# A change to a kernel

A Trainium2 kernel in raw Bass for eight cores. Each change is traced through the code before it is run; then its result is given, and at the end why.

## The inputs

From the reference program:

~~~python
D_MODEL = 1024
BATCH = 8
SEQ = 2048
DEPTH = 2
DEC_BATCH = 128
DEC_SEQ = 1
GM_HEADS = 4
GM_HEAD_DIM = D_MODEL // 8
GM_WIDTH = GM_HEADS * GM_HEAD_DIM
GM_CHUNK = 128
ML_HEADS = 4
ML_HEAD_DIM = D_MODEL // 8
ML_WIDTH = ML_HEADS * ML_HEAD_DIM
ML_CONV = 4
ML_CHUNK = 64
D_MIX = GM_WIDTH + ML_WIDTH
N_IN = 2 * GM_WIDTH + 2 * ML_WIDTH + 2 * ML_HEADS
MEM_TOKENS = 256
XA_HEADS = 4
XA_HEAD_DIM = D_MODEL // XA_HEADS
D_FF = 4 * D_MODEL
EPS = 1e-6
NEG = -1e30
def setup_inputs(seed: int = 0) -> dict:
    key = jax.random.key(seed)
    ks = iter(jax.random.split(key, 48))
    f32 = jnp.float32
    nrm = lambda shape, s: s * jax.random.normal(next(ks), shape, f32)
    gain = lambda shape: 1.0 + nrm(shape, 0.02)
    H, Dh = ML_HEADS, ML_HEAD_DIM
    return {
        "x_prompt": nrm((BATCH, SEQ, D_MODEL), 1.0),
        "x_sample": nrm((DEC_BATCH, DEC_SEQ, D_MODEL), 1.0),
        "mem_prompt": nrm((BATCH, MEM_TOKENS, D_MODEL), 1.0),
        "cache_mem_k": nrm((DEPTH, DEC_BATCH, MEM_TOKENS, XA_HEADS, XA_HEAD_DIM), 1.0),
        "cache_mem_v": nrm((DEPTH, DEC_BATCH, MEM_TOKENS, XA_HEADS, XA_HEAD_DIM), 1.0),
        "state_C": nrm((DEPTH, DEC_BATCH, H, Dh, Dh), 0.1),
        "state_n": nrm((DEPTH, DEC_BATCH, H, Dh), 0.1),
        "state_m": 2.0 + nrm((DEPTH, DEC_BATCH, H), 0.5),
        "state_conv": nrm((DEPTH, DEC_BATCH, ML_CONV - 1, ML_WIDTH), 1.0),
        "norm_mix_g": gain((DEPTH, D_MODEL)),
        "w_in": nrm((DEPTH, D_MODEL, N_IN), D_MODEL ** -0.5),
        "gm_v_norm_g": gain((DEPTH, GM_WIDTH)),
        "gm_ws": nrm((DEPTH, GM_HEADS, GM_CHUNK, GM_CHUNK), GM_CHUNK ** -0.5),
        "gm_bs": 1.0 + nrm((DEPTH, GM_HEADS, GM_CHUNK), 0.1),
        "ml_conv_w": nrm((DEPTH, ML_CONV, ML_WIDTH), 0.5),
        "ml_conv_b": nrm((DEPTH, ML_WIDTH), 0.01),
        "ml_wq": nrm((DEPTH, H, Dh, Dh), Dh ** -0.5),
        "ml_wk": nrm((DEPTH, H, Dh, Dh), Dh ** -0.5),
        "ml_wv": nrm((DEPTH, H, Dh, Dh), Dh ** -0.5),
        "ml_b_i": nrm((DEPTH, H), 0.1),
        "ml_b_f": jnp.linspace(3.0, 6.0, H, dtype=f32)[None, :] + nrm((DEPTH, H), 0.1),
        "ml_out_norm_g": gain((DEPTH, ML_WIDTH)),
        "ml_skip": 1.0 + nrm((DEPTH, ML_WIDTH), 0.1),
        "w_out": nrm((DEPTH, D_MIX, D_MODEL), D_MIX ** -0.5),
        "norm_mem_g": gain((DEPTH, D_MODEL)),
        "w_ck": nrm((DEPTH, D_MODEL, D_MODEL), D_MODEL ** -0.5),
        "w_cv": nrm((DEPTH, D_MODEL, D_MODEL), D_MODEL ** -0.5),
        "norm_xa_g": gain((DEPTH, D_MODEL)),
        "w_cq": nrm((DEPTH, D_MODEL, D_MODEL), D_MODEL ** -0.5),
        "w_co": nrm((DEPTH, D_MODEL, D_MODEL), D_MODEL ** -0.5),
        "norm_ffn_g": gain((DEPTH, D_MODEL)),
        "w_up": nrm((DEPTH, D_MODEL, D_FF), D_MODEL ** -0.5),
        "w_down": nrm((DEPTH, D_FF, D_MODEL), D_FF ** -0.5),
        "norm_f_g": gain((D_MODEL,)),
    }
~~~

## The kernel

This version passes the check below. Parts that the changes do not touch are left out, as marked.

~~~python
import math
from contextlib import ExitStack
import numpy as np
import concourse.bass as bass
import concourse.mybir as mybir
from concourse.bass_utils import run_bass_kernel_spmd
F32 = mybir.dt.float32
BF16 = mybir.dt.bfloat16
AF = mybir.ActivationFunctionType
ALU = mybir.AluOpType
AX = mybir.AxisListType
NCORES = 8
DEPTH = 2
D = 1024
NP = 2048
NS = 16
NT = NP // 128
MEM = 256
NIN = 2056
DFF = 4096
EPS = 1e-6
KS = 128.0 ** -0.5
SC = 1.0 / 16.0
GT = 2
GW = GT * 128
NG = NT // GT
R = NS
IN_SPECS = [
# ... lines 29 to 36 left out
    ("ml_out_norm_g", [DEPTH, 512]), ("ml_skip", [DEPTH, 512]), ("w_out", [DEPTH, D, D]),
    ("norm_mem_g", [DEPTH, D]), ("w_ck", [DEPTH, D, D]), ("w_cv", [DEPTH, D, D]),
    ("norm_xa_g", [DEPTH, D]), ("w_cq", [DEPTH, D, D]), ("w_co", [DEPTH, D, D]),
    ("norm_ffn_g", [DEPTH, D]), ("w_up", [DEPTH, D, DFF]), ("w_down", [DEPTH, DFF, D]),
    ("norm_f_g", [D]),
]
OUT_SPECS = [
    ("y_p", [NP, D]), ("y_s", [NS, D]), ("mk_o", [DEPTH, MEM, D]), ("mv_o", [DEPTH, MEM, D]),
    ("C_p", [DEPTH, 4, 128, 128]), ("n_p", [DEPTH, 4, 128]), ("m_p", [DEPTH, 4]), ("cv_p", [DEPTH, 3, 512]),
    ("C_s", [DEPTH, NS, 4, 128, 128]), ("n_s", [DEPTH, NS, 512]), ("m_s", [DEPTH, NS, 4]),
    ("cv_s", [DEPTH, NS, 3, 512]), ("gv_s", [DEPTH, NS, 512]),
]
RG, RX, RU, RV, RO, RM, RQ, RK, RKT, RE, RVV, RTOT = 0, 1, 3, 5, 7, 9, 11, 13, 15, 17, 18, 20
def merge(a, na, b, nb):
    ia = ib = 0
    while ia < na or ib < nb:
        if ib >= nb or (ia < na and ia * nb <= ib * na):
            next(a)
            ia += 1
        else:
            next(b)
            ib += 1
def lead(order, a, na, b, nb):
    for c in order:
        next(a if c == "a" else b)
    merge(a, na - order.count("a"), b, nb - order.count("b"))
def weave(a, na, b, nb):
    ia = ib = 0
    while ia < na or ib < nb:
        if ib >= nb or (ia < na and ia * nb <= ib * na):
            next(a)
            ia += 1
        else:
            next(b)
            ib += 1
        yield
class Steps:
    def __init__(self, sem, names):
        self.sem = sem
        self.names = {n: i + 1 for i, n in enumerate(names)}
        self.per = len(names)
        self.done = 0
    def at(self, l, name):
        return l * self.per + self.names[name]
    def inc(self, ins, l, name):
        self.done += 1
        assert self.done == self.at(l, name), name
        ins.then_inc(self.sem, 1)
def v4(ap, n=128):
    return ap.rearrange("p (h x) -> p h x", h=4)
def bc4(ap, r, n=128):
    return ap.unsqueeze(2).to_broadcast([r, 4, n])
def build_nc():
    nc = bass.Bass("TRN2", target_bir_lowering=False)
    I = {n: nc.dram_tensor(n, s, F32, kind="ExternalInput").ap() for n, s in IN_SPECS}
    O = {n: nc.dram_tensor(n, s, F32, kind="ExternalOutput").ap() for n, s in OUT_SPECS}
    with ExitStack() as top:
        def sem(name):
            return top.enter_context(nc.semaphore(name))
# ... lines 96 to 98 left out
        def sb(name, shape, dt, where=place):
            nbytes = int(np.prod(shape[1:])) * mybir.dt.size(dt)
            t = nc.alloc_sbuf_tensor_at(name, shape, dt, offset=where[0])
            where[0] += (nbytes + 31) // 32 * 32
            assert where[0] <= end, (name, where[0])
            return t
# ... lines 105 to 110 left out
        onesb = sb("onesb", [1, 128], BF16)
# ... lines 112 to 129 left out
        WsT = sb("WsT", [128, 4, 128], BF16, pl)
        bsr = sb("bsr", [1, 4, 128], BF16, pl)
# ... lines 132 to 136 left out
        hT = sb("hT", [128, 3, 8, GW], BF16, pl)
        uT_at = pl[0]
        uT = sb("uT", [128, 4, GW], BF16, pl)
        vtok = sb("vtok", [128, GT, 512], BF16, pl)
# ... lines 141 to 163 left out
        ST = sb("ST", [128, 4, 128], BF16, pl)
# ... lines 165 to 176 left out
        Gm = sb("G", [4, 4, GW], F32, pl)
# ... lines 178 to 260 left out
        KV = sb("KV", [128, 3, 2, D], F32, pl)
# ... lines 262 to 272 left out
        hqd = nc.dram_tensor("hqd", [DEPTH, R, D], F32, kind="Internal").ap()
# ... lines 274 to 283 left out
        PS = top.enter_context(nc.psum_tensor("PS", [128, 8, 512], F32))
        PT = PS[:, 7, :].bitcast(BF16).rearrange("p (a b x) -> p a b x", a=2, b=4)
        PF = [PS[:, 7 - i, :].bitcast(BF16)[:, 0:512].rearrange("p (b x) -> p b x", b=4) for i in range(2)]
        PSB = PS[:, 3:5, :].rearrange("p a (b x) -> p a b x", b=2)
        PSC = PS[:, 5:7, :].rearrange("p a (b x) -> p a b x", b=2)
        PH = PS[:, 3, :].bitcast(BF16).rearrange("p (a h x) -> p a h x", a=2, h=4)[:, 0]
# ... lines 290 to 302 left out
        s_wsm = sem("wqkv_loaded")
# ... lines 304 to 306 left out
        s_prepv = sem("mixer_prep_dve")
        s_prepp = sem("mixer_prep_pool")
        s_rfull = sem("ring_filled")
        s_rf = [sem("ring_emptied%d" % i) for i in range(2)]
# ... lines 311 to 313 left out
        s_vtok = sem("v_normed")
# ... lines 315 to 349 left out
        SPE = Steps(sem("sample_pe"), ["par", "tr", "qkv", "qT", "dec"]
                    + sum([["qC%d" % i] + ["kv%d" % (i // 2)] * (i % 2 == 0) for i in range(8)], []) + ["ym0", "ym1", "op0", "op1"])
        SACT = Steps(sem("sample_act"), ["uv", "th", "e0", "ln", "e1", "e3", "cxT", "qv", "k",
                                         "ym0", "ym1"])
        SPOOL = Steps(sem("sample_pool"), ["hz", "vr0", "vrs", "hr0", "hrs"])
        SDVE = Steps(sem("sample_dve"), ["mask", "hsum", "num0", "par", "pr0", "pr1", "cv", "cb", "gif", "fab", "ca0", "cab", "xmb", "cask",
# ... lines 356 to 383 left out
        APE = Steps(sem("sattn_pe"), ["hq0", "hq1", "sct", "pt"] + ["av%d" % s for s in range(R)] + ["atT", "co0", "co1"])
        AACT = Steps(sem("sattn_act"), ["hq0", "hq1", "exp", "att", "atT"])
        APOOL = Steps(sem("sattn_pool"), ["attz"])
        ADVE = Steps(sem("sattn_dve"), ["sc%d_%d" % (s, m) for s in range(R) for m in range(2)]
# ... lines 388 to 395 left out
        N_MIX, N_MIXS, N_MEM, N_ATTS, N_ATT, N_FFN, N_PER = 0, 16, 17, 19, 20, 36, 53
        def barrier(e, k):
            e.drain().then_inc(s_bar, 1)
            e.wait_ge(s_bar, 5 * k)
        def nslot(n, rows):
            t = n % N_PER - N_ATT
            return nsta[0:rows, t, :] if 0 <= t < 33 and n < DEPTH * N_PER else nst[0:rows, n % 8, :]
        SQ = list(range(4))
# ... lines 404 to 409 left out
        def sq_at(n):
            t = n % N_PER - N_ATT
            if n >= DEPTH * N_PER or not -1 <= t < 33:
                return n
            return n + 4 if t < 0 else n - 1 if t < 4 else n - t + SQ.index(t)
# ... lines 415 to 429 left out
        def pool_rstd(e, n, rows):
            ns = nslot(n, rows)
            e.wait_ge(s_ss, sq_at(n) + 1)
            e.tensor_scalar(out=ns[:, 1:2], in0=ns[:, 0:1], scalar1=1.0 / D, scalar2=EPS,
                            op0=ALU.mult, op1=ALU.add).then_inc(s_r0, 1)
            e.wait_ge(s_r0, sq_at(n) + 1)
            e.tensor_tensor(out=ns[:, 1:2], in0=ns[:, 1:2], in1=mhalf[0:rows, 0:1],
                            op=ALU.pow).then_inc(s_rs, 1)
        def dve_scale(e, n, xin, rows):
            e.wait_ge(s_rs, sq_at(n) + 1)
            e.scalar_tensor_tensor(out=hn[0:rows, n % 2, :], in0=xin, scalar=nslot(n, rows)[:, 1:2], in1=gbc[0:rows, :],
                                   op0=ALU.mult, op1=ALU.mult).then_inc(s_hn, 1)
        def pe_transpose(e, n, rows, halves=(0, 1)):
            e.wait_ge(s_hn, n + 1)
            for hf in halves:
                if 2 * n + hf > 0:
                    e.wait_ge(s_hT, 2 * n + hf)
                for kk in range(4):
                    k = hf * 4 + kk
                    ins = e.transpose(PT[:, hf, kk, 0:rows], hn[0:rows, n % 2, k * 128:(k + 1) * 128],
                                      identb[0:rows, 0:rows])
                ins.then_inc(s_hnT, 1)
        def act_copy_out(e, n, dst, rows, halves=(0, 1)):
            for hf in halves:
                e.wait_ge(s_hnT, 2 * n + hf + 1)
                e.activation(out=dst[:, hf * 4:(hf + 1) * 4, :], in_=PT[:, hf, :, 0:rows],
                             func=AF.Copy).then_inc(s_hT, 1)
        def ring(G, r):
            last = G % NG == NG - 1
            i = RTOT * G + 2 * (G // NG) + r + (2 if last and r >= RM else 0)
            return i % 2, i // 2, i + 1
        def ring_z(l, q):
            i = RTOT * (NG * l + NG - 1) + 2 * l + RM + q
            return i % 2, i // 2, i + 1
        G0, G1, G2, G3 = [Gm[:, i, :] for i in range(4)]
        def pe_prep(e, l):
            e.wait_ge(s_mixc, 160 * (l + 1))
            e.transpose(PS[:, 2, 0:28], pstage[0:28, :], identf[0:28, 0:28]).then_inc(s_prep, 1)
            e.wait_ge(s_prepp, l + 1)
            for h in range(4):
                ins = e.transpose(PS[:, 3, 128 * h:128 * (h + 1)], wsm[:, h, :], identf[:])
            ins.then_inc(s_prep, 1)
        def pe_mixN(e, l, g, j, halves=(0, 1)):
            pe_transpose(e, l * N_PER + N_MIX + GT * g + j, 128, halves)
        def pe_mixA(e, l, g):
            G = l * NG + g
            p = g % 2
            hx = hT[:, g % 3]
            def fill(r):
                b, k, full = ring(G, r)
                if k > 0:
                    e.wait_ge(s_rf[b], k)
                return PS[:, b, :]
            ps = fill(RG)
            e.wait_ge(s_hT, 2 * (l * N_PER + N_MIX + GT * g + GT))
            for k in range(8):
                if g == 0 and k == 0:
                    e.wait_ge(s_win["g"], 16 * (l + 1))
                for q in range(2):
                    ins = e.matmul(ps[32 * q:32 * q + 4, 0:GW], lhsT=Win[:, k, 2048 + 4 * q:2052 + 4 * q], rhs=hx[:, k, :],
                                   start=k == 0, stop=k == 7)
            ins.then_inc(s_rfull, 1)
            yield
            for r, c0 in ((RX, 1024), (RU, 0)):
                for c in range(2):
                    ps = fill(r + c)
                    if g == 0 and c == 0:
                        e.wait_ge(s_win["x" if r == RX else "u"], 16 * (l + 1))
                    for hh in range(2):
                        o = c0 + (2 * c + hh) * 128
                        for k in range(8):
                            ins = e.matmul(ps[:, hh * GW:(hh + 1) * GW], lhsT=Win[:, k, o:o + 128], rhs=hx[:, k, :],
                                           start=k == 0, stop=k == 7)
                    ins.then_inc(s_rfull, 1)
                    yield
            for j in range(GT):
# ... lines 506 to 508 left out
                for k in range(8):
                    ins = e.matmul(ps, lhsT=hx[:, k, j * 128:(j + 1) * 128], rhs=Win[:, k, 512:1024],
                                   start=k == 0, stop=k == 7)
                ins.then_inc(s_rfull, 1)
                yield
            for c in range(2):
# ... lines 515 to 517 left out
                for hh in range(2):
                    o = 1536 + (2 * c + hh) * 128
                    for k in range(8):
                        ins = e.matmul(ps[:, hh * GW:(hh + 1) * GW], lhsT=Win[:, k, o:o + 128], rhs=hx[:, k, :],
                                       start=k == 0, stop=k == 7)
                ins.then_inc(s_rfull, 1)
                if g == NG - 1:
                    pe_transpose(e, l * N_PER + N_MIXS, R, (c,))
                yield
            for j in range(GT):
                if g == NG - 1 and j == 1:
                    pe_smp_in(e, l)
                yield
            for c in range(2):
                ps = fill(RM + c)
                if c == 0:
                    e.wait_ge(s_vtok, GT * (G + 1))
                    if g == 0:
                        e.wait_ge(s_wsm, 64 * (l + 1))
                        e.wait_ge(s_prepv, 2 * (l + 1))
                e.matmul(ps, lhsT=onesb[0:1, 0:128], rhs=bsr[0:1, 2 * c:2 * c + 2, :].unsqueeze(2).to_broadcast([1, 2, GT, 128]),
                         start=True, stop=False)
                for hh in range(2):
                    h = 2 * c + hh
                    for j in range(GT):
                        o = hh * GW + j * 128
                        ins = e.matmul(ps[:, o:o + 128], lhsT=vtok[:, j, h * 128:(h + 1) * 128], rhs=WsT[:, h, :],
                                       start=False, stop=hh == 1 and j == GT - 1)
                ins.then_inc(s_rfull, 1)
                yield
            for r, w in ((RQ, wq), (RK, wk)):
                for c in range(2):
                    ps = fill(r + c)
                    e.wait_ge(s_ca, 2 * G + c + 1)
                    for hh in range(2):
                        h = 2 * c + hh
                        ins = e.matmul(ps[:, hh * GW:(hh + 1) * GW], lhsT=w[:, h, :], rhs=caT[p][:, h, :], start=True, stop=True)
                    ins.then_inc(s_rfull, 1)
                    yield
            for j in range(GT):
                sl = slice(j * 128, (j + 1) * 128)
                ps = fill(RKT + j)
                for h in range(4):
                    ins = e.matmul(ps[:, h * 128:(h + 1) * 128], lhsT=caT[p][:, h, sl], rhs=wk[:, h, :], start=True, stop=True)
                ins.then_inc(s_rfull, 1)
                if g + 1 < NG and j == 1:
                    pe_mixN(e, l, g + 1, 0, (0,))
                yield
            ps = fill(RE)
            e.wait_ge(s_g, 9 * (G + 1))
            for q, Gq in enumerate((G1, G0)):
                for j in range(GT):
                    o = q * 8 + j * 4
                    e.transpose(ps[:, o:o + 4], Gq[0:4, j * 128:(j + 1) * 128], identf[0:4, 0:4])
            e.matmul(ps[:, 16:24], lhsT=onesf[0:4, :], rhs=Gd[:, :, :].rearrange("p h j -> p (h j)"), start=True, stop=True)
            for j in range(GT):
                ins = e.transpose(ps[:, 24 + j * 4:28 + j * 4], G3[0:4, j * 128:(j + 1) * 128], identf[0:4, 0:4])
            ins.then_inc(s_rfull, 1)
            if g + 1 < NG:
                pe_mixN(e, l, g + 1, 0, (1,))
            yield
            for j in range(GT):
# ... lines 580 to 582 left out
                for h in range(4):
                    ins = e.matmul(ps[:, h * 128:(h + 1) * 128], lhsT=xmb[:, h, sl], rhs=wv[:, h, :], start=True, stop=True)
                ins.then_inc(s_rfull, 1)
                if g + 1 < NG:
                    pe_mixN(e, l, g + 1, 1, (j,))
                yield
        def pe_mixB(e, l, g):
            G = l * NG + g
            p = g % 2
            def scores(j):
                sl = slice(j * 128, (j + 1) * 128)
                b, k, full = ring(G, RKT + j)
                e.wait_ge(s_rf[b], k + 1)
                for h in range(4):
                    ins = e.matmul(PS[:, 2, h * 128:(h + 1) * 128], lhsT=kT[p][:, h, sl], rhs=qT[p][:, h, sl],
                                   start=True, stop=True)
                ins.then_inc(s_S, 1)
            scores(0)
            for j in range(GT):
                T = GT * G + j
# ... lines 603 to 650 left out
        def pe_mix_end(e, l):
            for cc in range(4):
                ins = e.transpose(PS[0:3, 2, cc * 128:(cc + 1) * 128], xmT[:, cc, GW:GW + 3], identf[:])
            ins.then_inc(s_mend, 1)
            e.wait_ge(s_mendv, 3 * l + 1)
            e.matmul(PS[:, 3, 0:4], lhsT=onesf[0:4, :], rhs=Gd[:, :, 0], start=True, stop=True).then_inc(s_mend, 1)
            e.wait_ge(s_mendv, 3 * l + 3)
            e.transpose(PS[0:4, 4, 0:128], nflat[:].rearrange("p a b -> p (a b)"), identf[:]).then_inc(s_mend, 1)
        def act_mixN(e, l, g, j, halves=(0, 1)):
            n = l * N_PER + N_MIX + GT * g + j
            act_copy_out(e, n, hT[:, g % 3, :, j * 128:(j + 1) * 128], 128, halves)
        def act_mixsq(e, l, g, j):
            if l == 0:
                e.wait_ge(s_x[g], 16)
            act_sumsq(e, l * N_PER + N_MIX + GT * g + j, xP[:, GT * g + j, :], 128)
        def act_mixA(e, l, g):
            G = l * NG + g
            p = g % 2
            def full(r):
                b, k, n = ring(G, r)
                e.wait_ge(s_rfull, n)
                return PS[:, b, :]
            def freed(r):
                return s_rf[ring(G, r)[0]]
            def conv_tanh(c):
                e.wait_ge(s_cv, 12 * G + 6 * c + 6)
                e.activation(out=tht[:, 2 * c:2 * c + 2, :], in_=cacc[:, 2 * c:2 * c + 2, :], func=AF.Tanh).then_inc(s_th, 1)
            ps = full(RG)
            e.activation(out=Gm[:, 0, :], in_=ps[0:4, 0:GW], func=AF.Identity, bias=bif[:, 0:1])
            e.activation(out=Gm[:, 1, :], in_=ps[32:36, 0:GW], func=AF.Identity, bias=bif[:, 1:2]).then_inc(freed(RG), 1)
            yield
            for c in range(2):
# ... lines 683 to 686 left out
                for hh in range(2):
                    cc = 2 * c + hh
                    ins = e.activation(out=cacc[:, cc, :], in_=ps[:, hh * GW:(hh + 1) * GW], func=AF.Identity,
                                       scale=pcol[:, 12 + cc:13 + cc], bias=pcol[:, 16 + cc:17 + cc])
                ins.then_inc(freed(RX + c), 1)
                yield
            for c in range(2):
                ps = full(RU + c)
                e.activation(out=uT[:, 2 * c:2 * c + 2, :], in_=ps.rearrange("p (a x) -> p a x", a=2),
                             func=AF.Gelu_apprx_tanh).then_inc(freed(RU + c), 1)
                if g + 1 < NG:
                    act_mixsq(e, l, g + 1, c)
# ... lines 699 to 703 left out
            for j in range(GT):
                ps = full(RV + j)
                b, k, _ = ring(G, RV + j)
                e.activation(out=vg[:, j, :], in_=ps, func=AF.Gelu_apprx_tanh).then_inc(s_rf[b], 1)
                e.wait_ge(s_rf[b], k + 1)
                e.activation(out=vtok[:, j, :], in_=vg[:, j, :], func=AF.Square,
                             accum_out=vst[:, j, 0:1]).then_inc(s_vss, 1)
                yield
            for c in range(2):
                conv_tanh(c)
                ps = full(RO + c)
                e.activation(out=sigo[p][:, 2 * c:2 * c + 2, :], in_=ps.rearrange("p (a x) -> p a x", a=2), func=AF.Tanh,
                             scale=0.5).then_inc(freed(RO + c), 1)
                if g == NG - 1:
                    if c == 0:
                        e.wait_ge(SPOOL.sem, SPOOL.at(l, "hz"))
                    act_copy_out(e, l * N_PER + N_MIXS, hTs[:, :, 0:R], R, (c,))
                yield
            for j in range(GT):
                if g == NG - 1 and j == 1:
                    act_smp_in(e, l)
                yield
            for c in range(2):
                if c == 1:
                    e.wait_ge(s_g, 9 * G + 1)
                    e.activation(out=G2, in_=G2, func=AF.Exp, scale=-1.0).then_inc(s_ga, 1)
                    e.wait_ge(s_ga, 2 * G + 1)
                    e.activation(out=G2, in_=G2, func=AF.Ln, bias=1.0).then_inc(s_ga, 1)
                yield
            for r, dst, scl in ((RQ, qT, 1.0), (RK, kT, KS)):
                for c in range(2):
                    ps = full(r + c)
                    e.activation(out=dst[p][:, 2 * c:2 * c + 2, :], in_=ps.rearrange("p (a x) -> p a x", a=2), func=AF.Copy,
                                 scale=scl).then_inc(freed(r + c), 1)
                    yield
            for j in range(GT):
                ps = full(RKT + j)
                e.activation(out=Ktok[p][:, j, :], in_=ps, func=AF.Copy, scale=KS).then_inc(freed(RKT + j), 1)
                if g + 1 < NG and j == 1:
                    if g >= 2:
                        e.wait_ge(s_op, 4 * (G - 1))
                    act_mixN(e, l, g + 1, 0, (0,))
                yield
            ps = full(RE)
            e.activation(out=Em[:, p, 0:3, :], in_=ps[:, 0:24].rearrange("p (q x) -> p q x", q=3), func=AF.Exp)
            e.activation(out=Em[:, p, 3, :], in_=ps[:, 24:32], func=AF.Exp, scale=-1.0).then_inc(freed(RE), 1)
            if g + 1 < NG:
                act_mixN(e, l, g + 1, 0, (1,))
            yield
            for j in range(GT):
                if g + 1 < NG:
                    act_mixN(e, l, g + 1, 1, (j,))
                yield
        def act_mixB(e, l, g):
            G = l * NG + g
            for j in range(GT):
                T = GT * G + j
# ... lines 761 to 774 left out
        def act_mix_end(e, l):
            e.wait_ge(s_mend, 3 * l + 1)
            e.activation(out=mend[0:3, :], in_=PS[0:3, 2, :], func=AF.Copy).then_inc(s_mends, 1)
            e.wait_ge(s_mend, 3 * l + 2)
            e.activation(out=emf[:].rearrange("p a b -> p (a b)"), in_=PS[:, 3, 0:4], func=AF.Exp,
                         scale=-1.0).then_inc(s_mends, 1)
            e.wait_ge(s_mend, 3 * l + 3)
            e.activation(out=nend[0:4, :], in_=PS[0:4, 4, 0:128], func=AF.Copy).then_inc(s_mends, 1)
        def dve_prep(e, l):
            e.wait_ge(s_gbc, 16 * (4 * l + 1))
            e.wait_ge(s_prep, 2 * l + 1)
            e.tensor_scalar(out=pcol[:, 24:28], in0=PS[:, 2, 24:28], scalar1=0.5 * 128.0 ** 0.5, scalar2=None, op0=ALU.mult)
            e.tensor_scalar(out=pcol[:, 0:24], in0=PS[:, 2, 0:24], scalar1=0.5, scalar2=None, op0=ALU.mult).then_inc(s_prepv, 1)
            e.wait_ge(s_prep, 2 * l + 2)
            e.tensor_copy(out=WsT[:], in_=PS[:, 3, :].rearrange("p (h t) -> p h t", h=4)).then_inc(s_prepv, 1)
            e.wait_ge(s_prepv, 2 * (l + 1))
        def dve_mixN(e, l, g, j):
            dve_scale(e, l * N_PER + N_MIX + GT * g + j, xP[:, GT * g + j, :], 128)
        def dve_mixA(e, l, g):
            G = l * NG + g
            p = g % 2
            def full(r):
                b, k, n = ring(G, r)
                e.wait_ge(s_rfull, n)
                return PS[:, b, :]
            def emptied(r):
                b, k, _ = ring(G, r)
                e.wait_ge(s_rf[b], k + 1)
            def conv(c):
                for jj in range(3):
                    for cc in (2 * c, 2 * c + 1):
                        acc = cacc[:, cc, :]
                        if jj > 0:
                            e.wait_ge(s_cv, 12 * G + 6 * c + 2 * jj - 1 + cc % 2)
                        e.scalar_tensor_tensor(out=acc, in0=xmT[:, cc, jj:jj + GW], scalar=pcol[:, jj * 4 + cc:jj * 4 + cc + 1],
                                               in1=acc, op0=ALU.mult, op1=ALU.add).then_inc(s_cv, 1)
            def act(c):
                e.wait_ge(s_th, 2 * G + c + 1)
                e.scalar_tensor_tensor(out=caT[p][:, 2 * c:2 * c + 2, :], in0=tht[:, 2 * c:2 * c + 2, :], scalar=1.0,
                                       in1=cacc[:, 2 * c:2 * c + 2, :], op0=ALU.add, op1=ALU.mult).then_inc(s_ca, 1)
            def vnorm(j):
                e.wait_ge(s_vrs, GT * G + j + 1)
                e.scalar_tensor_tensor(out=vtok[:, j, :], in0=vg[:, j, :], scalar=vst[:, j, 1:2], in1=gvbc[:],
                                       op0=ALU.mult, op1=ALU.mult).then_inc(s_vtok, 1)
            yield
            yield
# ... lines 821 to 827 left out
            conv(1)
            yield
            for j in range(GT):
                if g == NG - 1 and j == 0:
                    dve_scale(e, l * N_PER + N_MIXS, xS[:, :], R)
                yield
            for j in range(GT):
                vnorm(j)
                yield
            for c in range(2):
                act(c)
                yield
            for c in range(2):
                ps = full(RM + c)
                e.tensor_tensor(out=hT[:, g % 3, 2 * c:2 * c + 2, :], in0=ps.rearrange("p (a x) -> p a x", a=2),
                                in1=uT[:, 2 * c:2 * c + 2, :], op=ALU.mult).then_inc(s_rf[ring(G, RM + c)[0]], 1)
                yield
            e.wait_ge(s_ga, 2 * G + 2)
            e.scalar_tensor_tensor(out=G1, in0=G1, scalar=0.0, in1=G2, op0=ALU.min, op1=ALU.subtract).then_inc(s_g, 1)
            e.wait_ge(s_g, 9 * G + 2)
            for j in range(GT):
                sl = slice(j * 128, (j + 1) * 128)
                e.tensor_tensor_scan(out=G2[:, sl], data0=G1[:, sl], data1=onesf[0:4, :], initial=0.0,
                                     op0=ALU.add, op1=ALU.min).then_inc(s_g, 1)
            yield
            e.tensor_tensor_scan(out=G3, data0=G1, data1=G0, initial=mc[:, 0:1] if g > 0 else 0.0,
                                 op0=ALU.add, op1=ALU.max).then_inc(s_g, 1)
            yield
            e.wait_ge(s_g, 9 * G + 5)
            e.tensor_copy(out=mc[:, 0:1], in_=G3[:, GW - 1:GW]).then_inc(s_g, 1)
            e.tensor_tensor(out=G1, in0=G2, in1=G3, op=ALU.subtract).then_inc(s_g, 1)
            yield
            e.tensor_tensor(out=G0, in0=G0, in1=G2, op=ALU.subtract).then_inc(s_g, 1)
            e.tensor_tensor(out=Gd[:], in0=G2[:, 127:GW:128].unsqueeze(1).to_broadcast([4, 4, GT]),
                            in1=identf[0:4, 0:4].unsqueeze(2).to_broadcast([4, 4, GT]), op=ALU.mult).then_inc(s_g, 1)
            yield
            for j in range(GT):
                if g + 1 < NG:
                    dve_mixN(e, l, g + 1, j)
                yield
            yield
            for j in range(GT):
                if j == 0:
                    emptied(RE)
                w = Em[:, p, 1, 4 * j:4 * j + 4].rearrange("p (a b) -> p a b", a=2)
                e.tensor_copy(out=cV[:, p, j, :, :, 128], in_=w)
                ps = full(RVV + j)
                e.tensor_tensor(out=cV[:, p, j, :, :, 0:128], in0=ps.rearrange("p (a b x) -> p a b x", a=2, b=2),
                                in1=w.unsqueeze(3).to_broadcast([128, 2, 2, 128]),
                                op=ALU.mult).then_inc(s_rf[ring(G, RVV + j)[0]], 1)
                yield
        def dve_mixB(e, l, g):
            G = l * NG + g
            p = g % 2
            for j in range(GT):
                T = GT * G + j
                sl = slice(j * 128, (j + 1) * 128)
                def sm(i):
                    return small[:, j, i, :, :]
# ... lines 887 to 890 left out
                e.tensor_tensor(out=ST[:], in0=PS[:, 2, :].rearrange("p (h t) -> p h t", h=4),
                                in1=maskst[:, :].unsqueeze(1).to_broadcast([128, 4, 128]), op=ALU.mult).then_inc(s_ST, 1)
                yield
                e.wait_ge(s_num, T + 1)
# ... lines 895 to 911 left out
                e.tensor_tensor(out=hct[:, j, :].rearrange("p (a b x) -> p a b x", a=2, b=2), in0=PSB[:, :, :, 0:128],
                                in1=sm(3).unsqueeze(3).to_broadcast([128, 2, 2, 128]), op=ALU.mult).then_inc(s_hct, 1)
                yield
                e.wait_ge(s_hcT, T + 1)
# ... lines 916 to 933 left out
        def dve_mix_end(e, l):
            e.wait_ge(s_cst, NT * (l + 1))
            e.tensor_tensor(out=Gd[:, :, 0], in0=G3[:, GW - 1:GW].to_broadcast([4, 4]), in1=identf[0:4, 0:4],
                            op=ALU.mult).then_inc(s_mendv, 1)
            e.wait_ge(s_mends, 3 * l + 2)
            e.tensor_tensor(out=Ctmp[:], in0=Cst[:], in1=emf[:].unsqueeze(3).to_broadcast([128, 2, 2, 129]),
                            op=ALU.mult).then_inc(s_mendv, 1)
            e.wait_ge(s_mendv, 3 * l + 2)
            e.tensor_copy(out=nflat[:], in_=Ctmp[:, :, :, 128]).then_inc(s_mendv, 1)
        def pool_const(e):
# ... lines 944 to 947 left out
            e.memset(onesf[:], 1.0).then_inc(s_const, 1)
            e.memset(onesb[:], 1.0).then_inc(s_const, 1)
            e.wait_ge(s_const, 3)
            e.affine_select(out=maskst[:], in_=onesf[:], pattern=[[1, 128]], compare_op=ALU.is_ge, fill=0.0, base=0,
# ... lines 952 to 960 left out
        def pool_mix_loads(e, l):
            def win(c, c0, c1):
                e.dma_start(out=Win[:, :, c0:c1], in_=I["w_in"][l][:, c0:c1].rearrange("(k p) n -> p k n", p=128)).then_inc(
                    s_win[c], 16)
# ... lines 965 to 968 left out
            win("o", 1536, 2048)
            e.dma_start(out=wq[:], in_=I["ml_wq"][l].rearrange("h d e -> d h e")).then_inc(s_wsm, 16)
            e.dma_start(out=wk[:], in_=I["ml_wk"][l].rearrange("h d e -> d h e")).then_inc(s_wsm, 16)
            e.dma_start(out=wv[:], in_=I["ml_wv"][l].rearrange("h d e -> d h e")).then_inc(s_wsm, 16)
            e.dma_start(out=bsr[:], in_=I["gm_bs"][l].rearrange("(o h) t -> o h t", o=1)).then_inc(s_wsm, 16)
            e.dma_start(out=Wout[:], in_=I["w_out"][l].rearrange("(k p) n -> p k n", p=128)).then_inc(s_wout, 16)
            e.wait_ge(s_mixc, 160 * (l + 1))
            e.affine_select(out=wsm[:], in_=wsm[:], pattern=[[0, 4], [-1, 128]], compare_op=ALU.is_ge, fill=0.0, base=0,
                            channel_multiplier=1).then_inc(s_prepp, 1)
        def pool_prep(e, l):
            if l == 0:
                pool_mix_loads(e, l)
            e.memset(Cst[:], 0.0).then_inc(s_cset, 1)
            e.memset(Cbf[:], 0.0).then_inc(s_cset, 1)
        def pool_mixA(e, l, g):
            G = l * NG + g
# ... lines 985 to 995 left out
            b, k, _ = ring(G, RX + 1)
            e.wait_ge(s_rf[b], k + 1)
            e.tensor_copy(out=xmb[:, :, :], in_=xmT[:, :, 3:GW + 3]).then_inc(s_xmb, 1)
            yield
# ... lines 1000 to 1025 left out
        def pool_mixB(e, l, g):
            G = l * NG + g
            for j in range(GT):
                T = GT * G + j
# ... lines 1030 to 1045 left out
            def row(out, in_, **kw):
                e.dma_start(out=out, in_=in_, **kw).then_inc(s_mixc, 16)
# ... lines 1048 to 1057 left out
        def sp_mix_end(e, l):
            e.wait_ge(s_mends, 3 * l + 1)
            e.dma_start(out=O["cv_p"][l], in_=mend[0:3, :]).then_inc(s_mst, 16)
            e.dma_start(out=O["m_p"][l].rearrange("(p o) -> p o", o=1), in_=G3[0:4, GW - 1:GW]).then_inc(s_mst, 16)
            e.wait_ge(s_mendv, 3 * l + 2)
            e.dma_start(out=O["C_p"][l].rearrange("(a b) k v -> k a b v", a=2), in_=Ctmp[:, :, :, 0:128]).then_inc(s_mst, 16)
            e.wait_ge(s_mends, 3 * l + 3)
            e.dma_start(out=O["n_p"][l], in_=nend[0:4, :]).then_inc(s_mst, 16)
        NSMP = 15
        KVB = (2, 3, 5, 6)
        def hs(t, h, n=32):
            return t[32 * h:32 * h + n]
        def pe_smp_in(e, l):
            e.wait_ge(s_hT, 2 * (l * N_PER + N_MIXS) + 2)
            for q in range(2):
                b, n, full = ring_z(l, q)
                e.wait_ge(s_rf[b], n)
                for i, c0 in enumerate(((0, 512), (1024, 1536))[q]):
                    for k in range(8):
                        for h in range(4):
                            ins = e.matmul(PS[32 * h:32 * h + 32, b, i * 128:(i + 1) * 128], lhsT=hTs[:, k, :],
                                           rhs=Win[:, k, c0 + h * 128:c0 + (h + 1) * 128], start=k == 0, stop=k == 7)
                if q == 0:
                    for k in range(8):
                        for h in range(4):
                            ins = e.matmul(PS[32 * h:32 * h + 32, b, 256:258], lhsT=hTs[:, k, :],
                                           rhs=Win[:, k, 2048 + h:2056:4], start=k == 0, stop=k == 7)
                ins.then_inc(s_rfull, 1)
        def act_smp_in(e, l):
            b, n, full = ring_z(l, 0)
            e.wait_ge(s_rfull, full)
            SACT.inc(e.activation(out=uvs[:], in_=PS[:, b, 0:256].rearrange("p (a x) -> p a x", a=2),
                                  func=AF.Gelu_apprx_tanh), l, "uv")
            e.activation(out=zg[:], in_=PS[:, b, 256:258], func=AF.Copy).then_inc(s_rf[b], 1)
            b, n, full = ring_z(l, 1)
            e.wait_ge(s_rfull, full)
            e.activation(out=xms[:], in_=PS[:, b, 0:128], func=AF.Copy)
            e.activation(out=os_[:], in_=PS[:, b, 128:256], func=AF.Tanh, scale=0.5).then_inc(s_rf[b], 1)
            e.wait_ge(SACT.sem, SACT.at(l, "uv"))
            e.activation(out=zj[:], in_=uvs[:, 1, :], func=AF.Square, accum_out=gs[:, 0:1])
        def pool_ckv(e, l):
            e.wait_ge(s_rfull, ring_z(l, 1)[2])
            for w, name, s_w in ((Wck, "w_ck", s_wck), (Wcv, "w_cv", s_wcv)):
                e.dma_start(out=w[:], in_=I[name][l].rearrange("(k p) n -> p k n", p=128)).then_inc(s_w, 16)
# ... lines 1102 to 1189 left out
            def after(name):
                e.wait_ge(SDVE.sem, SDVE.at(l, name))
            def act(name):
                e.wait_ge(SACT.sem, SACT.at(l, name))
            def pe(name):
                e.wait_ge(SPE.sem, SPE.at(l, name))
            def tt(name, out, in0, in1, op):
                SDVE.inc(e.tensor_tensor(out=out, in0=in0, in1=in1, op=op), l, name)
            def ts(name, out, in0, s, op):
                SDVE.inc(e.tensor_scalar(out=out, in0=in0, scalar1=s, scalar2=None, op0=op), l, name)
            def stt(name, out, in0, s, in1, op0, op1, **kw):
                SDVE.inc(e.scalar_tensor_tensor(out=out, in0=in0, scalar=s, in1=in1, op0=op0, op1=op1, **kw), l, name)
            def g(i):
                return gs[:, i:i + 1]
            def wvmask(j):
                tt("wvm%d" % j, wvm[:], wv_s[:].unsqueeze(1).to_broadcast([128, 4, 128]),
                   mask32[:, 4 * j:4 * j + 4].unsqueeze(2).to_broadcast([128, 4, 128]), ALU.mult)
# ... lines 1207 to 1338 left out
        def pool_smp_rows(e, l):
            G = l * NG + NG - 1
            e.wait_ge(s_rfull, ring(G, RVV + 1)[2])
            e.wait_ge(s_op, 4 * G)
            e.memset(cs[:], 0.0).then_inc(s_szero, 1)
            e.memset(n0[:], 0.0).then_inc(s_szero, 1)
            e.memset(m0[:], 0.0).then_inc(s_szero, 1)
        def c_load(e, l, i):
            e.dma_start(out=C0t[i % 4], in_=I["sC"][l, 2 * i:2 * i + 2].rearrange("s h k v -> k s h v")).then_inc(s_c0[i % 4], 16)
        def sp_smp_rows(e, l):
            def row(out, in_, **kw):
                e.dma_start(out=out, in_=in_, **kw).then_inc(s_sld, 16)
            G = l * NG + NG - 1
            e.wait_ge(s_hn, l * N_PER + N_MIXS + 1)
            e.dma_start(out=gbc[:], in_=I["norm_mem_g"][l].partition_broadcast(128)).then_inc(s_gbc, 16)
            b, k, _ = ring(G, RM + 1)
            e.wait_ge(s_rf[b], k + 1)
            e.dma_start(out=memt[:], in_=I["mem"].rearrange("(t p) d -> p t d", p=128)).then_inc(s_mem, 16)
            e.wait_ge(s_ca, 2 * (G + 1))
# ... lines 1358 to 1371 left out
            def out(o, i, **kw):
                e.dma_start(out=o, in_=i, **kw).then_inc(s_sst, 16)
# ... lines 1374 to 1398 left out
        def pe_memn(e, l):
            for mt in range(2):
                pe_transpose(e, l * N_PER + N_MEM + mt, 128)
                yield
        def act_memn(e, l):
            n = l * N_PER + N_MEM
            e.wait_ge(s_mem, 16 * (l + 1))
            for mt in range(2):
                act_sumsq(e, n + mt, memt[:, mt, :], 128)
            e.wait_ge(s_op, 4 * (l * NG + NG - 1))
            for mt in range(2):
                act_copy_out(e, n + mt, mnT[:, :, mt * 128:(mt + 1) * 128], 128)
                yield
        def dve_memn(e, l):
            e.wait_ge(s_gbc, 16 * (4 * l + 2))
            for mt in range(2):
                dve_scale(e, l * N_PER + N_MEM + mt, memt[:, mt, :], 128)
                yield
        def pool_memn(e, l):
            for mt in range(2):
                pool_rstd(e, l * N_PER + N_MEM + mt, 128)
                yield
        NMK = 36
        def pe_memkv(e, l):
            i = NMK * l
            def fill():
                b, k = i % 2, i // 2
                if k > 0:
                    e.wait_ge(s_mev[b], k)
                return PS[:, b, :]
# ... lines 1429 to 1502 left out
        def dve_memkv(e, l):
            for q in range(NMK):
                i = NMK * l + q
                oi = 8 * l + q
                if q == 0:
                    e.wait_ge(s_mst, 64 * (l + 1))
                if q < 8:
                    mt, hf = (q % 4) // 2, q % 2
                    e.wait_ge(s_mev[i % 2], i // 2 + 1)
                    e.tensor_copy(out=(mkb if q < 4 else mvb)[:, mt, hf * 512:(hf + 1) * 512], in_=kvo[oi % 3][:]).then_inc(s_mkvb, 1)
                yield
        SB = (0, 1, 2)
        NATT, NATS = 98, 87
        def pe_att(e, l):
            n = l * N_PER + N_ATT
            def score(t, hp):
                u = 2 * (16 * l + t) + hp
                if hp == 0:
                    e.wait_ge(s_hT, 2 * (n + t + 1))
                if u >= 3:
                    e.wait_ge(s_ex, 2 * (u - 2))
                for k in range(8):
                    ins = e.matmul(PS[:, SB[u % 3], :], lhsT=hxT[:, t % 2, k, :], rhs=Aw[:, k, hp * 512:(hp + 1) * 512],
                                   start=k == 0, stop=k == 7)
                ins.then_inc(s_sc, 1)
            def turn(t):
                T = 16 * l + t
                e.wait_ge(s_pn, 2 * T + 2)
                if T > 0:
                    e.wait_ge(s_pTe, T)
                dst = PS[:, 3, :].bitcast(BF16)
                for h in range(4):
                    for mt in range(2):
                        o = (2 * h + mt) * 128
                        ins = e.transpose(dst[:, o:o + 128], Pn[:, t % 2, h, mt * 128:(mt + 1) * 128], identb[:])
                ins.then_inc(s_pTf, 1)
            def out(t, hf):
                T = 16 * l + t
# ... lines 1541 to 1643 left out
        def act_att(e, l):
            n = l * N_PER + N_ATT
            def square(t):
                act_sumsq(e, n + t, xP[:, t, :], 128)
            def spread(t, halves=(0, 1)):
                if t >= 2:
                    e.wait_ge(s_sc, 2 * (16 * l + t - 1))
                act_copy_out(e, n + t, hxT[:, t % 2], 128, halves)
            def exp(t, hp):
                u = 2 * (16 * l + t) + hp
                e.wait_ge(s_nm, u + 1)
                for hh in range(2):
                    e.activation(out=Pun[:, hp, hh, :], in_=PS[:, SB[u % 3], hh * MEM:(hh + 1) * MEM], func=AF.Exp,
                                 bias=sms[:, u % 4, 0, hh:hh + 1], accum_out=sms[:, u % 4, 1, hh:hh + 1]).then_inc(s_ex, 1)
            spread(0)
            yield
            for t in range(18):
# ... lines 1661 to 1669 left out
                if t <= 16:
                    if t > 0:
                        T = 16 * l + t - 1
# ... lines 1673 to 1695 left out
        def act_att_end(e, l):
            e.wait_ge(ADVE.sem, ADVE.at(l, "co1"))
            act_sumsq(e, l * N_PER + N_FFN + 16, xS[:, :], R)
# ... lines 1699 to 1725 left out
        def dve_att(e, l):
            n = l * N_PER + N_ATT
            def scale(t):
                e.wait_ge(s_hnT, 2 * (n + t - 1))
                dve_scale(e, n + t, xP[:, t, :], 128)
            def peak(t, hp):
                u = 2 * (16 * l + t) + hp
                e.wait_ge(s_sc, u + 1)
                e.tensor_reduce(out=sms[:, u % 4, 0, :], in_=PS[:, SB[u % 3], :].rearrange("p (a m) -> p a m", a=2),
                                axis=AX.X, op=ALU.max, negate=True).then_inc(s_nm, 1)
            def share(t, hp):
                u = 2 * (16 * l + t) + hp
                e.wait_ge(s_ex, 2 * u + 2)
                e.reciprocal(out=sms[:, u % 4, 2, :], in_=sms[:, u % 4, 1, :]).then_inc(s_rc, 1)
                e.wait_ge(s_rc, u + 1)
                if hp == 0 and t >= 2:
                    e.wait_ge(s_pTf, 16 * l + t - 1)
                for hh in range(2):
                    ins = e.tensor_scalar(out=Pn[:, t % 2, 2 * hp + hh, :], in0=Pun[:, hp, hh, :],
                                          scalar1=sms[:, u % 4, 2, hh:hh + 1], scalar2=None, op0=ALU.mult)
                ins.then_inc(s_pn, 1)
            def add(t, hf):
                e.wait_ge(s_of, 2 * (16 * l + t) + hf + 1)
                xv = xP[:, t, hf * 512:(hf + 1) * 512]
                e.tensor_tensor(out=xv, in0=PS[:, 5 + hf, :], in1=xv, op=ALU.add).then_inc(s_oa, 1)
# ... lines 1751 to 1777 left out
            def after(name):
                e.wait_ge(ADVE.sem, ADVE.at(l, name))
# ... lines 1780 to 1818 left out
        def pool_att(e, l):
            APOOL.inc(e.memset(att_s[:], 0.0), l, "attz")
            for t in SQ[4:-1]:
                pool_rstd(e, l * N_PER + N_ATT + t, 128 if t < 32 else R)
                if t == 15:
                    e.wait_ge(APE.sem, APE.at(l, "hq1"))
                    for c in range(2):
                        load_up(e, l, c)
        def kv_load(e, l, t):
            q = 2 * R * l + t
            e.dma_start(out=KV[:, q % 3], in_=I["ck" if t < R else "cv"][l, t % R].rearrange("(t p) d -> p t d", p=128)).then_inc(
                s_kv[q % 3], 16)
# ... lines 1831 to 1847 left out
        FB = ((0, 416), (416, 832), (832, 1248), (1248, 1664), (1664, NP + R))
        FUP, FDN = 20, 34
        def ffn_rows(j):
            return 128 if j < NT else R
        def ffn_x(j):
            return xP[:, j, :] if j < NT else xS[:, :]
        def up_index(l, c):
            return 4 * (2 * FUP + FDN) * l + (2 * FUP + FDN) * (c // 2) + FUP * (c % 2)
        def slot_value(l, c):
            return 16 * (l * (3, 3, 2)[c % 3] + c // 3 + 1)
# ... lines 1858 to 1870 left out
        def act_ffn_copy(e, l, j):
            n = l * N_PER + N_FFN + j
            rows = ffn_rows(j)
            for hf in range(2):
                e.wait_ge(s_hnT, 2 * n + hf + 1)
                e.activation(out=hfT[:, hf * 4:(hf + 1) * 4, j * 128:j * 128 + rows], in_=PF[hf][:, :, 0:rows],
                             func=AF.Copy).then_inc(s_hT, 1)
        def pe_ffn(e, l):
            n = l * N_PER + N_FFN
            def fill(i):
                if i >= 6:
                    e.wait_ge(s_ff[i % 6], i // 6)
                return PS[:, i % 6, :]
# ... lines 1884 to 1937 left out
        def add_index(l, fq, j):
            return up_index(l, 2 * fq) + 2 * FUP + 2 * j + 1
        def act_final(e, t):
            n = DEPTH * N_PER + t
            rows = ffn_rows(t)
            i = add_index(DEPTH - 1, 3, t)
            e.wait_ge(s_ff[i % 6], i // 6 + 1)
            if t >= 2:
                e.wait_ge(s_yo, t - 1)
            e.activation(out=hn[0:rows, n % 2, :], in_=ffn_x(t), func=AF.Square,
                         accum_out=nst[0:rows, n % 8, 0:1]).then_inc(s_ss, 1)
        def dve_ffn_scale(e, l, j):
            n = l * N_PER + N_FFN
            e.wait_ge(s_hnT, 2 * (n + j - 1))
            dve_scale(e, n + j, ffn_x(j), ffn_rows(j))
# ... lines 1953 to 1970 left out
        def dve_final(e, t):
            n = DEPTH * N_PER + t
            rows = ffn_rows(t)
            if t == 0:
                e.wait_ge(s_gbc, 16 * (4 * DEPTH + 1))
            e.wait_ge(s_rs, n + 1)
            if t >= 2:
                e.wait_ge(s_yst[t % 2], 16 * (t // 2))
            e.scalar_tensor_tensor(out=yo[0:rows, t % 2, :], in0=ffn_x(t), scalar=nst[0:rows, n % 8, 1:2], in1=gbc[0:rows, :],
                                   op0=ALU.mult, op1=ALU.mult).then_inc(s_yo, 1)
        def load_up(e, l, c):
            e.dma_start(out=Wup[:, c % 3], in_=I["w_up"][l][:, c * 512:(c + 1) * 512].rearrange(
                "(k p) n -> p k n", p=128)).then_inc(s_wup[c % 3], 16)
        def pool_ffn(e, l):
            n = l * N_PER + N_FFN
            def load_dn(c):
                e.dma_start(out=Wdn[c % 3][:], in_=I["w_down"][l][c * 512:(c + 1) * 512, :].rearrange(
                    "(k p) n -> p k n", p=128)).then_inc(s_wdn[c % 3], 16)
# ... lines 1989 to 2181 left out
            def _(e):
                pe_program(e)
            @block.scalar
            def _(e):
                act_program(e)
            @block.vector
            def _(e):
                dve_program(e)
            @block.gpsimd
            def _(e):
                pool_program(e)
            @block.sync
            def _(e):
                sp_program(e)
    return nc
_NC_CACHE = {}
# ... lines 2198 to 2241 left out
~~~

## The check

Each version is built for the chip and then run in the instruction-level simulator with its race detector on. The run must end, and the outputs must be finite and agree with the reference within bounds. A version can fail by a data race, a semaphore race, a deadlock, NaN or inf, wrong values, a read of memory that it has not written, or a refusal by the build. The simulator fills memory that was never written with NaN and refuses most reads of bytes that still belong to an earlier tile.

## Change 1, to the kernel above

~~~diff
--- before.py
+++ after.py
@@ -46,7 +46,7 @@
     ("C_s", [DEPTH, NS, 4, 128, 128]), ("n_s", [DEPTH, NS, 512]), ("m_s", [DEPTH, NS, 4]),
     ("cv_s", [DEPTH, NS, 3, 512]), ("gv_s", [DEPTH, NS, 512]),
 ]
-RG, RX, RU, RV, RO, RM, RQ, RK, RKT, RE, RVV, RTOT = 0, 1, 3, 5, 7, 9, 11, 13, 15, 17, 18, 20
+RG, RX, RU, RV, RO, RQ, RK, RKT, RM, RE, RVV, RTOT = 0, 1, 3, 5, 7, 9, 11, 13, 15, 17, 18, 20
 def merge(a, na, b, nb):
     ia = ib = 0
     while ia < na or ib < nb:
@@ -456,10 +456,10 @@
                              func=AF.Copy).then_inc(s_hT, 1)
         def ring(G, r):
             last = G % NG == NG - 1
-            i = RTOT * G + 2 * (G // NG) + r + (2 if last and r >= RM else 0)
+            i = RTOT * G + 2 * (G // NG) + r + (2 if last and r >= RQ else 0)
             return i % 2, i // 2, i + 1
         def ring_z(l, q):
-            i = RTOT * (NG * l + NG - 1) + 2 * l + RM + q
+            i = RTOT * (NG * l + NG - 1) + 2 * l + RQ + q
             return i % 2, i // 2, i + 1
         G0, G1, G2, G3 = [Gm[:, i, :] for i in range(4)]
         def pe_prep(e, l):
@@ -528,26 +528,12 @@
                 if g == NG - 1 and j == 1:
                     pe_smp_in(e, l)
                 yield
-            for c in range(2):
-                ps = fill(RM + c)
-                if c == 0:
-                    e.wait_ge(s_vtok, GT * (G + 1))
-                    if g == 0:
-                        e.wait_ge(s_wsm, 64 * (l + 1))
-                        e.wait_ge(s_prepv, 2 * (l + 1))
-                e.matmul(ps, lhsT=onesb[0:1, 0:128], rhs=bsr[0:1, 2 * c:2 * c + 2, :].unsqueeze(2).to_broadcast([1, 2, GT, 128]),
-                         start=True, stop=False)
-                for hh in range(2):
-                    h = 2 * c + hh
-                    for j in range(GT):
-                        o = hh * GW + j * 128
-                        ins = e.matmul(ps[:, o:o + 128], lhsT=vtok[:, j, h * 128:(h + 1) * 128], rhs=WsT[:, h, :],
-                                       start=False, stop=hh == 1 and j == GT - 1)
-                ins.then_inc(s_rfull, 1)
-                yield
             for r, w in ((RQ, wq), (RK, wk)):
                 for c in range(2):
                     ps = fill(r + c)
+                    if g == 0 and c == 0:
+                        e.wait_ge(s_wsm, 64 * (l + 1))
+                        e.wait_ge(s_prepv, 2 * (l + 1))
                     e.wait_ge(s_ca, 2 * G + c + 1)
                     for hh in range(2):
                         h = 2 * c + hh
@@ -562,6 +548,20 @@
                 ins.then_inc(s_rfull, 1)
                 if g + 1 < NG and j == 1:
                     pe_mixN(e, l, g + 1, 0, (0,))
+                yield
+            for c in range(2):
+                ps = fill(RM + c)
+                if c == 0:
+                    e.wait_ge(s_vtok, GT * (G + 1))
+                e.matmul(ps, lhsT=onesb[0:1, 0:128], rhs=bsr[0:1, 2 * c:2 * c + 2, :].unsqueeze(2).to_broadcast([1, 2, GT, 128]),
+                         start=True, stop=False)
+                for hh in range(2):
+                    h = 2 * c + hh
+                    for j in range(GT):
+                        o = hh * GW + j * 128
+                        ins = e.matmul(ps[:, o:o + 128], lhsT=vtok[:, j, h * 128:(h + 1) * 128], rhs=WsT[:, h, :],
+                                       start=False, stop=hh == 1 and j == GT - 1)
+                ins.then_inc(s_rfull, 1)
                 yield
             ps = fill(RE)
             e.wait_ge(s_g, 9 * (G + 1))
@@ -720,11 +720,9 @@
                     act_copy_out(e, l * N_PER + N_MIXS, hTs[:, :, 0:R], R, (c,))
                 yield
             for j in range(GT):
-                if g == NG - 1 and j == 1:
-                    act_smp_in(e, l)
-                yield
-            for c in range(2):
-                if c == 1:
+                if j == 1:
+                    if g == NG - 1:
+                        act_smp_in(e, l)
                     e.wait_ge(s_g, 9 * G + 1)
                     e.activation(out=G2, in_=G2, func=AF.Exp, scale=-1.0).then_inc(s_ga, 1)
                     e.wait_ge(s_ga, 2 * G + 1)
@@ -743,6 +741,8 @@
                     if g >= 2:
                         e.wait_ge(s_op, 4 * (G - 1))
                     act_mixN(e, l, g + 1, 0, (0,))
+                yield
+            for c in range(2):
                 yield
             ps = full(RE)
             e.activation(out=Em[:, p, 0:3, :], in_=ps[:, 0:24].rearrange("p (q x) -> p q x", q=3), func=AF.Exp)
@@ -837,11 +837,6 @@
             for c in range(2):
                 act(c)
                 yield
-            for c in range(2):
-                ps = full(RM + c)
-                e.tensor_tensor(out=hT[:, g % 3, 2 * c:2 * c + 2, :], in0=ps.rearrange("p (a x) -> p a x", a=2),
-                                in1=uT[:, 2 * c:2 * c + 2, :], op=ALU.mult).then_inc(s_rf[ring(G, RM + c)[0]], 1)
-                yield
             e.wait_ge(s_ga, 2 * G + 2)
             e.scalar_tensor_tensor(out=G1, in0=G1, scalar=0.0, in1=G2, op0=ALU.min, op1=ALU.subtract).then_inc(s_g, 1)
             e.wait_ge(s_g, 9 * G + 2)
@@ -864,6 +859,11 @@
             for j in range(GT):
                 if g + 1 < NG:
                     dve_mixN(e, l, g + 1, j)
+                yield
+            for c in range(2):
+                ps = full(RM + c)
+                e.tensor_tensor(out=hT[:, g % 3, 2 * c:2 * c + 2, :], in0=ps.rearrange("p (a x) -> p a x", a=2),
+                                in1=uT[:, 2 * c:2 * c + 2, :], op=ALU.mult).then_inc(s_rf[ring(G, RM + c)[0]], 1)
                 yield
             yield
             for j in range(GT):
~~~

### Trace

1. The hunks in order.
- Constants: RQ 9, RK 11, RKT 13, RM 15. RE 17, RVV 18 and RTOT 20 are unchanged.
- `ring` and `ring_z`: the last-group shift and the two sample entries now hang on RQ (9) instead of RM (which was 9).
- PE: the RM block (`bsr`, `vtok`, `WsT`, banks 0/1) moves behind RKT. The `s_wsm` and `s_prepv` waits move to RQ, and `s_vtok` stays with RM.
- ACT: the G2 Exp/Ln pair (`s_g`, `s_ga`) moves up into slot j==1. Two empty yields move behind RKT.
- DVE: the RM product into `hT[:, g % 3, 0:4]` moves behind `dve_mixN`.

2. Is the ring numbering consistent? Entries per group: RG 0, RX 1-2, RU 3-4, RV 5-6, RO 7-8, RQ 9-10, RK 11-12, RKT 13-14, RM 15-16, RE 17, RVV 18-19. PE fills in exactly that order. For G=0, RM+0 is i=15: bank 1, k=7, full=16. RE is i=17: bank 1, k=8, full=18. In the last group of layer 0 (G=7) the base is 140. `ring_z` gives 149 and 150, RQ starts at 140+9+2=151, RM is 157-158, RVV ends at 161. G=8 starts at 160+2=162. There is no gap and no double use, and `pe_smp_in` runs between RO and RQ, where 149/150 lie. Every entry after it satisfies `r >= RQ`. Closed.

3. Does each drainer follow the same order per bank? ACT drains RQ, RK, RKT (9-14) and RE (17). DVE drains RM (15, 16) and RVV. `fill(RM)` waits for 13 emptied by ACT, `fill(RE)` waits for 15 emptied by DVE, `fill(RVV)` for 16. Each increment of `s_rf[b]` is caused by a full entry whose fill waited for the previous increment, so two engines never race on one count. The banks likewise pass from PE to one reader and back.

4. Do the removed PE waits leave a read uncovered? `wq`, `wk`, `wv` and `bsr` are covered by `e.wait_ge(s_wsm, 64 * (l + 1))` at RQ c=0, before the first `wq` read. `WsT` needs `s_prepv`, taken at the same place, earlier on the same queue than RM. `vtok` keeps `s_vtok >= GT*(G+1)` at c=0.

5. Does the out projection still see the `hT` product? `scores` waits for RKT emptied. Formerly RM preceded RKT, so that wait covered RM; now it does not. PE itself, however, ran `fill(RE)` (15 emptied) and `fill(RVV)` (16 emptied) in `pe_mixA` of the same group, and each comes from the increment on the DVE product. If `pe_mixB(g)` follows `pe_mixA(g)`, as `cV` requires, the product is ordered. The projection itself is left out.

6. Does the product overwrite `hT` too soon? Its readers are the RG to RO matmuls of group g. DVE waits for `full(RM)`, incremented by a later matmul; the Trainium skill states that matmuls start and complete in program order. Closed.

7. `dve_mixN(g+1)` now runs before `full(RM)`. `dve_scale` writes `hn[n % 2]` with no wait of its own on `s_hnT` for the transposes of n-2. The last of those is `pe_mixN(e, l, g, 1, (1,))`, issued after the RVV+1 increment of group g-1, so `full(RVV + 1)` does not cover it. Formerly `full(RM)` of group g did. Is anything left? ACT waited on `s_hnT` for that half in `act_mixN(g, 1, (1,))`, and later in its queue does `conv_tanh`, incrementing `s_th`. DVE waits for `s_th >= 2 * G + c + 1` in `act(c)`, and for `s_ga`, both before `dve_mixN`. The chain transpose, `s_hnT`, ACT, `s_th`, DVE holds.

8. Deadlock between PE and DVE around RKT? PE after RKT+1 runs `pe_mixN(e, l, g + 1, 0, (0,))`, which waits for `s_hn` from `dve_mixN(g+1, 0)`. RM comes after that on PE. If DVE took RM first, it would wait for ever. The new DVE order is gates, `dve_mixN`, RM, so DVE reaches `s_hn` without RM. ACT at RKT j=1 copies the half after emptying RKT+1, so `fill(RM + 1)` is not held by it. RE on PE then needs `s_g >= 9 * (G + 1)`, reached before RM on DVE.

9. Gates: ACT at j==1 waits for `s_g >= 9 * G + 1`. DVE itself makes eight of the nine increments after its `s_ga` wait, so the first comes from a left-out line. Between the old and new ACT place there is only an empty yield in mixA, so nothing of mixA that a producer could need was passed over. DVE waits for `s_ga >= 2 * G + 2` at the gates as before.

10. Step counts for the merges. PE: 1+2+2+2+2+2+4+2+2+1+2=22. ACT keeps 22. DVE moves two yields and keeps its count. If DVE also has 22, `act` falls at 9-10 against RQ at 11-12, mixN at 15-16 against PE's wait at 16, RM at 17-18 on both. Interleaved mixB steps move against these, and `lead` orders are in left-out lines. PE's slack on `s_ca` falls from four steps to two; the one-step slack on mixN existed before. No cycle shows in the printed lines.

11. Buffers of one copy. `vtok` and `vg` are rewritten by ACT at RV of g+1, after `full(RV)`, which PE raises after RM of g and its `s_vtok` wait. `uT` is rewritten after `full(RU)` of g+1, and PE's `fill(RE)`/`fill(RVV)` waited for both products. `caT[p]` is double, and PE reads it before RM. `G0`/`G1` are rewritten after `full(RG)`, past PE's RE transposes.

12. `memt` in the last group: SP waits for `ring(G, RM + 1)` emptied, by name, so the wait moves with the block. DVE's RM+0 product and `vnorm` precede it on the DVE queue, and PE's `vtok` reads precede the full. SP next waits for `s_ca`, already passed. No printed wait in mixA's last group needs SP's later loads. `pool_ckv` waits for `ring_z(l, 1)`, still after the last `Win` read; RM already came after it in the old order.

13. Weighing: values are unchanged, the numbering is contiguous, and all moved waits precede their reads. The riskiest new access is the `hn` write in `dve_mixN` ahead of `full(RM)`, closed by `e.wait_ge(s_th, 2 * G + c + 1)`. The remaining doubt is a deadlock in the unseen interleave with mixB, or an unseen wait that relied on RM preceding RKT. The forecast is a pass.

Verdict before the run: it passes the check (chance of passing: 79 in 100).

### Result

The version passed the check. It also gave the right result on a Trainium2 chip.

## Why change 1 passed

A near version failed with a data race:

~~~text
RaceCondition: Single-core race (core 0)
READ(wq_57) without proper synchronization with prior op WRITE(wq_57) that updates wqkv_loaded to 16, but this READ only waited on wqkv_loaded >= 0. The prior op is SDMA packets on SWDGE queue 0 (qPoolDynamic) engines 0,1,2,3,4,5,6,7,8,9,10,11,12,13,14,15 (#5 on engine 0).
Prior Instruction I-22198 :  PL DMACopy out=[dt.bfloat16@wq_57_set:[[512, 128], [128, 4], [1, 128]]] in=[dt.float32@ml_wq_set:[[128, 128], [16384, 4], [1, 128]]] queue=qPoolDynamic mode=Copy oob_is_err=True cce_op=AluOpType.bypass single_packet=False ant_dge_precooked=False  update:S[wqkv_loaded]+=16
[cut]
~~~

From that version to this one:

~~~diff
--- before.py
+++ after.py
@@ -532,4 +532,7 @@
                 for c in range(2):
                     ps = fill(r + c)
+                    if g == 0 and c == 0:
+                        e.wait_ge(s_wsm, 64 * (l + 1))
+                        e.wait_ge(s_prepv, 2 * (l + 1))
                     e.wait_ge(s_ca, 2 * G + c + 1)
                     for hh in range(2):
@@ -551,7 +554,4 @@
                 if c == 0:
                     e.wait_ge(s_vtok, GT * (G + 1))
-                    if g == 0:
-                        e.wait_ge(s_wsm, 64 * (l + 1))
-                        e.wait_ge(s_prepv, 2 * (l + 1))
                 e.matmul(ps, lhsT=onesb[0:1, 0:128], rhs=bsr[0:1, 2 * c:2 * c + 2, :].unsqueeze(2).to_broadcast([1, 2, GT, 128]),
                          start=True, stop=False)
~~~

The move takes the RM block, which reads `bsr` and `WsT` and used to stand ahead of every printed PE read of `wq`, `wk` and `wv` in a layer, behind RQ, RK and RKT. The weight waits stood inside that block. On one PE queue they had covered every later matmul, so the easiest thing to lose was their cover of the `lhsT` reads of `wq` at RQ.

What keeps it right is `e.wait_ge(s_wsm, 64 * (l + 1))` under `if g == 0 and c == 0` in the RQ/RK loop, ahead of the first `lhsT=w[:, h, :]`. The count 64 is four loads of 16 (`wq`, `wk`, `wv`, `bsr`), so the full count also covers `bsr` and `wv` read later; `s_prepv` beside it covers `WsT`.

The near version left both waits in the RM block. Its message shows the consequence: the read of `wq_57` "only waited on wqkv_loaded >= 0", against the Pool-queue DMA that adds 16. The deciding rule is in the message, and the Trainium skill agrees: a DMA's data counts as landed only once its full increment has arrived. The message names the DMA but cuts the reader; the RQ matmul of the first group is the likely one, as `wq` has no other reader in the printed lines.

The trace in hindsight. The forecast was right. Step 4 decided it: it placed `s_wsm` and `s_prepv` before the first `wq` read, exactly where the near version failed.

Recounted: ring entries 9 to 19, `ring_z` 149 and 150, RQ at 151, RM at 157-158, next group at 162, and PE's 22 yields all hold.

Step 10, "PE's slack on `s_ca` falls from four steps to two", holds by its own indices: DVE's `act` at 9-10 against RQ formerly at 13-14 is four, now 11-12 is two. Step 9 miscounts in "only an empty yield": two yields lie between the old and new ACT place, the one that closes j==1 and the one of c==0; no other mixA work lies there, so its conclusion stands.

Steps 5, 9 and 10 rested on left-out lines: the out projection, the first `s_g` increment, the mixB steps. The pass settles the deadlock and unseen-wait doubts for the simulator, and the chip run gave the right result.

To carry over. When a block that is the first reader of loaded weights moves later on a queue, list the waits inside it and check that each still precedes the new first reader of every buffer its count covers.
